# A change to a kernel

A Trainium2 kernel in raw Bass. Each change is traced through the code before it is run; then its result is given, and at the end why.

## The inputs

From the reference program:

~~~python
D_MODEL = 1024
BATCH = 1
SEQ = 256
DEPTH = 2
PLE_DIM = 256
CHUNK = 128
EPS = 1e-6
N_BRANCH = 2
M_HEADS = 4
M_QK = 128
M_V = 256
M_INNER = M_HEADS * M_V
S_INNER = 2 * D_MODEL
S_HEADDIM = 64
S_HEADS = S_INNER // S_HEADDIM
S_GROUPS = 4
S_STATE = 128
S_CONV = 4
S_CONV_DIM = S_INNER + 2 * S_GROUPS * S_STATE
D_FF = 2816
SPLIT_SIZES = (M_HEADS * M_QK, M_HEADS * M_QK, M_INNER, M_INNER, M_HEADS, M_HEADS,
               S_INNER, S_CONV_DIM, S_HEADS, N_BRANCH * D_MODEL)
D_IN = 2 * M_HEADS * M_QK + 2 * M_INNER + 2 * M_HEADS + S_INNER + S_CONV_DIM + S_HEADS + N_BRANCH * D_MODEL
kernel_name = "hybrid_mlstm_ssd_macaron_trunk"
~~~

The reference program's inputs, by name, type and shape:

~~~text
x: float32 [1, 256, 1024]
p: float32 [2, 1, 256, 256]
g_ffn1: float32 [2, 1024]
w1_ffn1: float32 [2, 1024, 2816]
w3_ffn1: float32 [2, 1024, 2816]
w2_ffn1: float32 [2, 2816, 1024]
g_mix: float32 [2, 1024]
w_in: float32 [2, 1024, 10280]
b_igate: float32 [2, 4]
b_fgate: float32 [2, 4]
g_mlstm_head: float32 [2, 4, 256]
conv_w: float32 [2, 4, 3072]
conv_b: float32 [2, 3072]
dt_bias: float32 [2, 32]
a_log: float32 [2, 32]
d_skip: float32 [2, 32]
g_ssm_out: float32 [2, 2048]
w_branch_a: float32 [2, 1024, 1024]
w_branch_b: float32 [2, 2048, 1024]
w_out: float32 [2, 1024, 1024]
g_ffn2: float32 [2, 1024]
w1_ffn2: float32 [2, 1024, 2816]
w3_ffn2: float32 [2, 1024, 2816]
w2_ffn2: float32 [2, 2816, 1024]
g_ple: float32 [2, 1024]
w_ple_gate: float32 [2, 1024, 1024]
w_ple: float32 [2, 256, 1024]
g_final: float32 [1024]
~~~

## The kernel

This version passes the check below. Parts that the changes do not touch are left out, as marked.

~~~python
from contextlib import ExitStack
import concourse.bass as bass
from concourse import mybir
F32 = mybir.dt.float32
F32R = mybir.dt.float32r
BF16 = mybir.dt.bfloat16
ALU = mybir.AluOpType
ACT = mybir.ActivationFunctionType
AX_X = mybir.AxisListType.X
P = 128
EPS = 1e-6
RING = 3
def trunk(nc, T, out):
    DEPTH, D, FF = T["w1_ffn1"].shape
    S = T["x"].shape[1]
    CH = 128
    NC = S // CH
    D_IN = T["w_in"].shape[2]
    MH = T["b_igate"].shape[1]
    MV = T["g_mlstm_head"].shape[2]
    MQK = 128
    SH = T["dt_bias"].shape[1]
    SI = T["g_ssm_out"].shape[1]
    HP = SI // SH
    SCONV, CDIM = T["conv_w"].shape[1:]
    NG = 4
    EH = SH // NG
    PLE = T["p"].shape[3]
    KD = D // P
    NP = 2 * P
    FT = FF // NP
    assert NC == 2 and MH == NG and MV == 2 * P and EH * HP == 4 * P and PLE == 2 * P and S == NP
    assert D_IN == 2 * MH * MQK + 2 * MH * MV + 2 * MH + SI + CDIM + SH + 2 * D
    C_Q, C_K = 0, MH * MQK
    C_V = 2 * MH * MQK
    C_O = C_V + MH * MV
    C_IF = C_O + MH * MV
    C_Z = C_IF + 2 * MH
    C_X = C_Z + SI
    C_B = C_X + SI
    C_C = C_B + NG * P
    C_DT = C_X + CDIM
    C_G = C_DT + SH
    U_FFN = 3 * FT
    GU = 9
    BC, QK, X01, X23, V, Z0, Z1, O, GA = range(GU)
    K_MIX = U_FFN
    K_GB = K_MIX + NG * GU
    K_MERGE = K_GB + 4
    K_OUT = K_MERGE + 12
    K_FFN2 = K_OUT + 4
    K_PLE = K_FFN2 + U_FFN
    NU = K_PLE + 4
    NE = NG * GU + 4
    assert NU % RING == 0 and GU % RING == 0 and U_FFN % RING == 0 and FT % 2 == 1
    ctx = ExitStack()
    with ctx:
        top = [nc.sbuf_base + 64 if isinstance(nc.sbuf_base, int) else 1024]
        top[0] = (top[0] + 63) // 64 * 64
        def at(name, shape, dt, off):
            n = 1
            for d in shape[1:]:
                n *= d
            n *= 2 if dt == BF16 else 4
            return nc.alloc_sbuf_tensor_at(name, shape, dt, offset=off), off + (n + 31) // 32 * 32
        def sb(name, shape, dt=F32):
            t, top[0] = at(name, shape, dt, top[0])
            return t
# ... lines 69 to 78 left out
        U_HI, U_LO = (u_hi, u_hi, ha_hi, ha_hi), (u_lo, u_lo, ha_lo, ha_lo)
# ... lines 80 to 111 left out
        gcw = sb("gcw", [P, SCONV, 6])
        gcb = sb("gcb", [P, 6])
# ... lines 114 to 132 left out
        xcv, a = at("xcv", [P, 4, S], F32, a)
        bcv, a = at("bcv", [P, 2, S], F32, a)
        R, _ = at("R", [P, 2, 2, 2, P], F32R, a)
        cs, a = at("cs", [P, EH, P], F32, a)
# ... lines 137 to 148 left out
        st, a = at("st", [P, EH * HP], F32, a)
        xin, a = at("xin", [P, 2, 2, S + 3], F32, a)
        zth, a = at("zth", [P, 2, S], F32, a)
        vtok, a = at("vtok", [P, NC, 258], F32, a)
# ... lines 153 to 182 left out
        r_f, a5 = at("r_f", [MH, S], F32, a5)
        r_b, a5 = at("r_b", [MH, S], F32, a5)
        r_w, a5 = at("r_w", [MH, S], F32, a5)
        r_m, a5 = at("r_m", [MH, S], F32, a5)
        r_x, a5 = at("r_x", [MH, 6, P], F32, a5)
        assert a5 <= late_end
        top_all = max(a, a2, a3, a4, a5)
        assert top_all <= nc.sbuf_usable_end
        bank = [ctx.enter_context(nc.psum_tensor(f"bank{i}", [P, 512], F32)) for i in range(8)]
        def two(b):
            return bank[b][:, :].rearrange("p (m s) -> p m s", m=2)
        def half(q):
            return slice(q * (D // 2), (q + 1) * (D // 2))
        def chunk(c):
            return slice(c * P, (c + 1) * P)
        def four(x):
            return x[:, :, :].rearrange("p a b -> p (a b)").rearrange("p (k m) -> p k m", k=4)
        def rows(x):
            return x[:, :, :].rearrange("p a b -> p (a b)").rearrange("p (k m) -> p k m", k=2)
        names = """up0_done h1T_done res_done uT_done gate_done y_out_ready rB_ready z_tanh o_tanh gate_tanh evac par_ready rdiag_ready rB_done ydiag_ready yB_done yB_ready wsm_hi_ready wsm_ready pre_row_ready pre_ready acs_exp cs_ready y_done ysum_ready
            gtk_ready w_raw0 w_raw1 w_raw2 w_hi w_lo unit_done const_ready in_loaded par_loaded
            wsm_loaded p_loaded out_stored rows_done par_tr h_ready sq_ready var_ready rms_ready
             u_hi_ready u_lo_ready silu_done prod_done h1_hi_ready h1_ready small_done x_abs sp_exp
            dA_ready ea_ready cum_done cum_exp row_tr row_ready row_back tok_ready r_built seg_done exp_done
            conv_done tanh_done cv_ready scores_done d_ready p_exp pm_ready sct_ready cb_done cbm_done
            btok_ready m_ready xtr_done xw_ready heads_done cst_ready num0_ready yi_done im_done st_ready
            inter_ready num1_ready nsq_ready hvar_ready hrms_ready hn_ready hnT_done y_ready zth_ready
            ha32_ready ha_hi_ready ha_ready group_ready group_free ysq_ready yb_hi_ready yb_ready yss_done
            yvar_ready yrms_ready merge_read mrg_ready m_hi_ready m_lo_ready ple_tanh pt_done pt_ready pp_done
            pp_ready g_fin_loaded row_bcast dve_chain pool_chain""".split()
        sem = {n: ctx.enter_context(nc.semaphore(n)) for n in names}
        w_raw = [sem["w_raw0"], sem["w_raw1"], sem["w_raw2"]]
        block = ctx.enter_context(nc.Block())
        class Chain:
            def __init__(self, eng, s):
                self.eng, self.s, self.n = eng, s, 0
            def add(self, ins):
                ins.then_inc(self.s, 1)
                self.n += 1
            def wait(self):
                if self.n:
                    self.eng.wait_ge(self.s, self.n)
            def clear(self):
                if self.n:
                    self.eng.wait_ge(self.s, self.n)
                    self.eng.sem_clear(self.s)
                self.n = 0
        @block.sync
        def _(sp):
            def load(k, slot, src, dst, lay):
                sp.wait_ge(sem["w_lo"], lay * NU + k + 1)
                n = src.shape[1] // 2
                sp.dma_start(dst[:, 0:n], src[:, 0:n]).then_inc(w_raw[slot], 16)
                sp.dma_start(dst[:, n:], src[:, n:]).then_inc(w_raw[slot], 16)
            def cols(w, lay, c0, slot):
                src = w[lay].rearrange("(k p) m -> p k m", p=P)[:, :, c0:c0 + NP]
                return src, raw[slot][:, :, :]
            def dcols(w, lay, c0, slot):
                src = w[lay].rearrange("(k p) m -> p k m", p=P)[:, :, bass.ds(c0, NP)]
                return src, raw[slot][:, :, :]
            def wide(k, w, lay, rows0, c0):
                slot = k % RING
                sp.wait_ge(sem["w_lo"], lay * NU + k + 1)
                src = w[lay].rearrange("(k p) m -> p k m", p=P)[:, rows0:rows0 + 4, c0:c0 + 512]
                dst = four(raw[slot])
                sp.dma_start(dst[:, 0:2], src[:, 0:2]).then_inc(w_raw[slot], 16)
                sp.dma_start(dst[:, 2:4], src[:, 2:4]).then_inc(w_raw[slot], 16)
            def pair(k, slot, w1, w3, lay, rows0, c0):
                sp.wait_ge(sem["w_lo"], lay * NU + k + 1)
                dst = four(raw[slot])
                for i, w in enumerate((w1, w3)):
                    src = w[lay].rearrange("(k p) m -> p k m", p=P)[:, rows0:rows0 + 4, bass.ds(c0, NP)]
                    sp.dma_start(dst[:, :, i * NP:(i + 1) * NP], src).then_inc(w_raw[slot], 16)
            def tall(k, slot, w, lay, j):
                src = w[lay, bass.ds(j * NP, NP), :].rearrange("(k p) m -> p k m", p=P)
                load(k, slot, src, rows(raw[slot]), lay)
            def ffn(k0, w1, w3, w2, lay):
                for r in range(2):
                    pair(k0 + r, (k0 + r) % RING, w1, w3, lay, 4 * r, 0)
                for j in range(FT - 1):
                    a, b, c = [(k0 + 2 + r) % RING for r in range(3)]
                    pair(k0 + 2 + j * 3, a, w1, w3, lay, 0, (j + 1) * NP)
                    pair(k0 + 3 + j * 3, b, w1, w3, lay, 4, (j + 1) * NP)
                    tall(k0 + 4 + j * 3, c, w2, lay, j)
                tall(k0 + U_FFN - 1, (k0 + U_FFN - 1) % RING, w2, lay, FT - 1)
            W = T["w_in"]
# ... lines 269 to 273 left out
                    def two_cols(p, ca):
                        s = (K_MIX + p) % RING
                        wv = W[lay].rearrange("(k p) m -> p k m", p=P)
                        sp.wait_ge(sem["w_lo"], lay * NU + g * GU + (K_MIX + p + 1))
                        sp.dma_start(raw[s][:, :, 0:P], wv[:, :, bass.ds(ca, P)]).then_inc(w_raw[s], 16)
                        sp.dma_start(raw[s][:, :, P:NP], wv[:, :, bass.ds(ca + NG * P, P)]).then_inc(w_raw[s], 16)
                    def one(p, c):
                        s = (K_MIX + p) % RING
                        load(K_MIX + g * GU + p, s, *dcols(W, lay, c, s), lay)
# ... lines 283 to 314 left out
        def _(pool):
# ... lines 316 to 331 left out
            ch.clear()
            def power(n, ready, src, done, dst):
                pool.wait_ge(sem[ready], n)
                g_.tensor_tensor(dst, src, m_half[:, :].broadcast_to([P, dst.shape[1]]), ALU.pow).then_inc(sem[done], 1)
            def row_norm(n):
                power(n + 1, "var_ready", var[:, :], "rms_ready", rms[:, :])
            for lay in range(DEPTH):
                row_norm(lay * 4)
                row_norm(lay * 4 + 1)
                with nc.gpsimd.Fori(0, NG) as g:
                    G = pool.snap(lay * NG + g)
# ... lines 343 to 349 left out
                    g_.tensor_copy(gdk[:, :], dcol[:, bass.ds(g * 4, 4)])
                    g_.tensor_copy(ghn[:, :], par[:, bass.ds(g * 2 + 136, 2)]).then_inc(sem["group_ready"], 1)
                    for c in range(NC):
                        for b in range(4):
# ... lines 354 to 362 left out
                        if c == 0:
                            pool.wait_ge(sem["tok_ready"], lay * 2 + 2)
                            g_.tensor_copy(gtk[:, :].unsqueeze(2), tokc[:, :, bass.ds(g, 1)]).then_inc(sem["gtk_ready"], 1)
                    pool.wait_ge(sem["p_exp"], G + 1)
                    g_.tensor_tensor(pm[:, :, :], pm[:, :, :], tri_le[:, :].unsqueeze(1).broadcast_to([P, NC, P]),
                                     ALU.mult).then_inc(sem["pm_ready"], 1)
                    pool.wait_ge(sem["cbm_done"], G + 1)
                    for c in range(NC):
                        pool.wait_ge(sem["exp_done"], G * 4 + (2 * c + 2))
# ... lines 372 to 388 left out
        def _(act):
# ... lines 390 to 403 left out
            def hi(lay, k, k3, slot):
                act.wait_ge(w_raw[slot], (lay * (NU // RING) + k3 + 1) * 32)
                act.wait_ge(sem["unit_done"], lay * NU + k + 1)
                a_.activation(whi[slot][:, :, :], raw[slot][:, :, :], ACT.Copy).then_inc(sem["w_hi"], 1)
            def shi(lay, k):
                lay, k = lay + k // NU, k % NU
                if lay < DEPTH:
                    hi(lay, k, k // RING, k % RING)
            def features(lay, n, c, order):
                N = lay * 4 + n
                for q in range(2):
                    act.wait_ge(sem["uT_done"], N * 4 + 2 * c + q + 1)
                    for k in range(4 * q, 4 * q + 4):
                        a_.activation(U_HI[n][:, k, chunk(c)], bank[order[2 * c + q]][:, chunk(k % 4)], ACT.Copy,
                                      scale=par[:, 144 + 8 * n + k:145 + 8 * n + k]).then_inc(sem["u_hi_ready"], 1)
            def mean_square(lay, n, c):
                N = lay * 4 + n
                for q in range(2):
                    act.wait_ge(sem["h_ready"], N * 4 + (4 if c else 2 if n % 4 else 3))
                    if N + c:
                        act.wait_ge(sem["sq_ready"], N * 4 + 2 * c + q - 1)
                    a_.activation(squares[:, q, :], h[:, c, half(q)], ACT.Square, scale=(2 if n == 3 else 1) * D ** -0.5,
                                  accum_out=msq[:, q, c:c + 1]).then_inc(sem["sq_ready"], 1)
            def norm(lay, n, order, weights):
                features(lay, n, 0, order)
                if n == 1:
                    features(lay, n, 1, order)
                    weights()
                    mean_square(lay, n, 0)
                else:
                    weights()
                    mean_square(lay, n, 0)
                    features(lay, n, 1, order)
                mean_square(lay, n, 1)
            def row_scale(lay, n):
                act.wait_ge(sem["rB_done"], lay + 1)
                a_.activation(rB[:, :], bank[6][:, S:2 * S], ACT.Copy).then_inc(sem["rB_ready"], 1)
            def ffn(lay, f, k0):
                F = lay * 2 + f
                def silu(done_sem, done_value, c, b):
                    act.wait_ge(sem[done_sem], done_value)
                    a_.activation(sa[:, c, :], bank[6 - 2 * b + c][:, 0:NP], ACT.Silu,
                                  scale=rms[:, c:c + 1]).then_inc(sem["silu_done"], 1)
                def h1_high(n, b):
                    act.wait_ge(sem["h1T_done"], n)
                    a_.activation(h1_hi[b][:, :, :], two(6 - 2 * b), ACT.Copy).then_inc(sem["h1_hi_ready"], 1)
# ... lines 450 to 456 left out
                    def sh(r):
                        k = k0 + 4 + 3 * b + r
                        hi(lay, k + jj * 6, k // RING + jj * 2, k % RING)
                    sh(0)
                    h1_high(F * FT + j + 1, b)
                    sh(1)
                    silu("up0_done", F * FT + j + 2, 0, 1 - b)
                    silu("unit_done", lay * NU + jj * 6 + (3 * b + k0 + 3 + RING + 1), 1, 1 - b)
                    if last:
                        h1_high(F * FT + FT, 0)
                    sh(2)
                with nc.scalar.Fori(0, (FT - 3) // 2) as jj:
                    block(jj, 0)
                    block(jj, 1)
                block((FT - 3) // 2, 0)
                block((FT - 3) // 2, 1, last=True)
                norm(lay, 2 * f + 1, (4, 5, 6, 7), lambda: shi(lay, k0 + U_FFN + 1))
            def groups(lay):
                def body(g, first):
                    G = act.snap(lay * NG + g)
                    def step(p):
                        k = K_MIX + p + 2
                        hi(lay, g * GU + k, g * (GU // RING) + k // RING, k % RING)
                    def scaled(p):
                        act.wait_ge(sem["evac"], lay * NE + g * GU + (p + RING + 1))
                    def tanh_conv(i, dst):
                        act.wait_ge(sem["conv_done"], G * 3 + (i + 1))
                        a_.activation(cth[:, :, :], dst, ACT.Tanh).then_inc(sem["tanh_done"], 1)
                    def decay(c):
                        for b in range(2):
                            act.wait_ge(sem["seg_done"], G * 8 + (4 * c + 2 * b + 4))
                            a_.activation(seg[:, c, 4 * b:4 * b + 4, :],
                                          bank[4 + 2 * c + b][:, :].rearrange("p (e t) -> p e t", e=4),
                                          ACT.Exp).then_inc(sem["exp_done"], 1)
                    def decay_from_start():
                        for b in range(2):
                            act.wait_ge(sem["seg_done"], G * 8 + 10)
                            a_.activation(cs[:, 4 * b:4 * b + 4, :], bank[4 + b][:, :].rearrange("p (e t) -> p e t", e=4),
                                          ACT.Exp).then_inc(sem["acs_exp"], 1)
                    def score_exp():
                        act.wait_ge(sem["d_ready"], G + 1)
                        a_.activation(pm[:, :, :], pm[:, :, :], ACT.Exp, scale=-1.0).then_inc(sem["p_exp"], 1)
                    step(0)
                    step(1)
                    if first:
                        row_scale(lay, 1)
                    tanh_conv(0, bcv[:, :, :])
                    if first:
                        act.wait_ge(sem["x_abs"], lay + 1)
                        a_.activation(sp_b[:, :, :], sp_a[:, :, :], ACT.Exp, scale=-1.0).then_inc(sem["sp_exp"], 1)
                        act.wait_ge(sem["row_bcast"], 1)
                        a_.activation(e_a[:, :], row_all[:, lay, 40:72], ACT.Exp).then_inc(sem["ea_ready"], 1)
                    step(2)
                    if not first:
                        decay(0)
                    step(3)
                    if first:
                        act.wait_ge(sem["cum_done"], lay + 1)
                        a_.activation(w_end[:, :], bank[7][:, 0:SH], ACT.Exp).then_inc(sem["cum_exp"], 1)
                        decay(0)
                        act.wait_ge(sem["row_back"], lay + 1)
                        tk = bank[6][:, 0:24].rearrange("p (a h) -> p a h", a=6)
                        a_.activation(tokc[:, 0:2, :], tk[:, 0:2, :], ACT.Copy).then_inc(sem["tok_ready"], 1)
                        a_.activation(tokc[:, 2:6, :], tk[:, 2:6, :], ACT.Exp).then_inc(sem["tok_ready"], 1)
                        tanh_conv(1, xcv[:, 0:2, :])
                    else:
                        tanh_conv(1, xcv[:, 0:2, :])
                        score_exp()
                        decay(1)
                        decay_from_start()
                    step(4)
                    if first:
                        score_exp()
                    tanh_conv(2, xcv[:, 2:4, :])
                    if first:
                        decay(1)
                        decay_from_start()
                    act.wait_ge(sem["gtk_ready"], G + 1)
                    act.wait_ge(sem["cbm_done"], G + 1)
                    a_.activation(ktok[:, :], bank[5][:, 384:512], ACT.Copy, scale=gtk[:, 5:6])
                    a_.activation(btok[:, :], bank[5][:, 256:384], ACT.Copy).then_inc(sem["btok_ready"], 1)
                    step(5)
                    scaled(Z0)
                    a_.activation(zth[:, :, :], zs[:, 0:2, :], ACT.Tanh, scale=0.5).then_inc(sem["z_tanh"], 1)
                    step(6)
                    act.wait_ge(sem["heads_done"], G + 1)
                    a_.activation(cst[:, 0:257], bank[3][:, 0:257], ACT.Copy).then_inc(sem["cst_ready"], 1)
                    a_.activation(num[:, 0, 0:257], bank[4][:, 0:257], ACT.Copy).then_inc(sem["num0_ready"], 1)
                    step(7)
                    scaled(Z1)
                    act.wait_ge(sem["zth_ready"], G * 2 + 1)
                    a_.activation(zth[:, :, :], zs[:, 2:4, :], ACT.Tanh, scale=0.5).then_inc(sem["z_tanh"], 1)
                    act.wait_ge(sem["im_done"], G + 1)
                    a_.activation(inter[:, 0:257], bank[3][:, 0:257], ACT.Copy, scale=gtk[:, 4:5]).then_inc(sem["inter_ready"], 1)
                    act.wait_ge(sem["yi_done"], G + 1)
                    a_.activation(st[:, :], bank[4][:, :], ACT.Copy).then_inc(sem["st_ready"], 1)
                    act.wait_ge(sem["num1_ready"], G + 1)
                    for c in range(NC):
                        squares = (pm, scT)[c][:, :, :].rearrange("p a b -> p (a b)")
                        i = a_.activation(squares, num[:, c, 0:MV], ACT.Square, accum_out=nss[:, c:c + 1])
                    i.then_inc(sem["nsq_ready"], 1)
                    step(8)
                    scaled(O)
                    a_.activation(osg[:, :, :], osg[:, :, :], ACT.Tanh, scale=0.5).then_inc(sem["o_tanh"], 1)
                    act.wait_ge(sem["ha32_ready"], G + 1)
                    a_.activation(ha_hi[:, bass.ds(g * 2, 2), :], osg[:, :, :], ACT.Copy).then_inc(sem["ha_hi_ready"], 1)
                    act.wait_ge(sem["y_ready"], G + 1)
                    a_.activation(zs[:, :, :], y_feat[:, bass.ds(g * 4, 4), :], ACT.Square).then_inc(sem["ysq_ready"], 1)
                    scaled(GA)
                    a_.activation(gate_a[:, bass.ds(g * 2, 2), :], gate_a[:, bass.ds(g * 2, 2), :], ACT.Tanh,
                                  scale=0.5).then_inc(sem["gate_tanh"], 1)
                body(0, True)
                with nc.scalar.Fori(1, NG) as g:
                    body(g, False)
            for lay in range(DEPTH):
# ... lines 572 to 585 left out
                for q in range(4):
                    shi(lay, K_GB + q + 2)
                    for t in range(4 * q, 4 * q + 4):
                        i = a_.activation(yb_hi[:, t, :], y_feat[:, t, :], ACT.Copy, scale=par[:, 120 + t:121 + t])
                    i.then_inc(sem["yb_hi_ready"], 1)
                    act.wait_ge(sem["evac"], lay * NE + (NG * GU + q + RING + 1))
                    a_.activation(gate_b[:, 2 * q:2 * q + 2, :], gate_b[:, 2 * q:2 * q + 2, :], ACT.Tanh, scale=0.5)\
                        .then_inc(sem["gate_tanh"], 1)
                act.wait_ge(sem["yB_done"], lay + 1)
# ... lines 595 to 615 left out
                def gate(done_sem, done_value, c, q):
                    act.wait_ge(sem[done_sem], done_value)
                    a_.activation(gate_t[c][:, :], bank[2 * c + q][:, :], ACT.Tanh, scale=rms[:, c:c + 1])\
                        .then_inc(sem["ple_tanh"], 1)
# ... lines 620 to 640 left out
        def _(dve):
# ... lines 642 to 651 left out
            def lo(lay, k, slot):
                dve.wait_ge(sem["w_hi"], lay * NU + k + 1)
                v_.tensor_tensor(wlo[slot][:, :, :], raw[slot][:, :, :], whi[slot][:, :, :].bitcast(F32),
                                 ALU.subtract).then_inc(sem["w_lo"], 1)
            def slo(lay, k):
                lay, k = lay + k // NU, k % NU
                if lay < DEPTH:
                    lo(lay, k, k % RING)
            def done(lay, k):
                dve.wait_ge(sem["unit_done"], lay * NU + k + (RING + 1))
            def scale_column(sums, scale, ready):
                for c in range(NC):
                    ch.add(v_.scalar_tensor_tensor(out=mdiag[:, c, :], in0=sums[:, c * P:(c + 1) * P], scalar=scale,
                                                   in1=ident[:, :], op0=ALU.mult, op1=ALU.mult,
                                                   accum_out=var[:, c:c + 1]))
                ch.wait()
                v_.tensor_scalar(var[:, :], var[:, :], EPS, None, ALU.add).then_inc(sem[ready], 1)
            def scale_diagonal(ready):
                for c in range(NC):
                    i = v_.tensor_scalar(rdiag[:, c, :], ident[:, :], rms[:, c:c + 1], None, ALU.mult)
                i.then_inc(sem[ready], 1)
            def variance(lay, n):
                N = lay * 4 + n
                dve.wait_ge(sem["sq_ready"], N * 4 + 4)
                v_.scalar_tensor_tensor(out=var[:, :], in0=msq[:, 0, :], scalar=(4 if n == 3 else 1) * EPS, in1=msq[:, 1, :],
                                        op0=ALU.add, op1=ALU.add).then_inc(sem["var_ready"], 1)
            def low(lay, n, c, order):
                N = lay * 4 + n
                for k in range(KD):
                    dve.wait_ge(sem["u_hi_ready"], N * 16 + c * KD + k // 4 * 4 + 4)
                    v_.scalar_tensor_tensor(out=U_LO[n][:, k, chunk(c)], in0=bank[order[2 * c + k // 4]][:, chunk(k % 4)],
                                            scalar=par[:, 144 + 8 * n + k:145 + 8 * n + k],
                                            in1=U_HI[n][:, k, chunk(c)].bitcast(F32), op0=ALU.mult, op1=ALU.subtract)\
                        .then_inc(sem["u_lo_ready"], 1)
            def residual(c, q):
                v_.scalar_tensor_tensor(out=h[:, c, half(q)], in0=bank[2 * c + q][:, :], scalar=0.5, in1=h[:, c, half(q)],
                                        op0=ALU.mult, op1=ALU.add).then_inc(sem["h_ready"], 1)
# ... lines 689 to 701 left out
            def row_scale(lay, n):
                variance(lay, n)
                dve.wait_ge(sem["rms_ready"], lay * 4 + n + 1)
                scale_diagonal("rdiag_ready")
            def by_token(x):
                return x.unsqueeze(1).broadcast_to([P, 2, S])
            def ffn(lay, f, k0):
                F = lay * 2 + f
                def product(n, done_sem, done_value, c, b):
                    dve.wait_ge(sem[done_sem], done_value)
                    dve.wait_ge(sem["silu_done"], n)
                    v_.scalar_tensor_tensor(out=h1f[:, c, :], in0=bank[6 - 2 * b + c][:, NP:2 * NP], scalar=rms[:, c:c + 1],
                                            in1=sa[:, c, :], op0=ALU.mult, op1=ALU.mult).then_inc(sem["prod_done"], 1)
                def h1_low(n, b):
                    dve.wait_ge(sem["h1_hi_ready"], n)
                    v_.tensor_tensor(h1_lo[b][:, :, :], two(6 - 2 * b), h1_hi[b][:, :, :].bitcast(F32),
                                     ALU.subtract).then_inc(sem["h1_ready"], 1)
# ... lines 719 to 724 left out
                def block(jj, b, last=False):
                    j = jj * 2 + b
                    k = k0 + 4 + 3 * b
                    lo(lay, jj * 6 + k, k % RING)
                    h1_low(F * FT + j + 1, b)
                    lo(lay, jj * 6 + (k + 1), (k + 1) % RING)
                    product(F * FT * 2 + j * 2 + 3, "up0_done", F * FT + j + 2, 0, 1 - b)
                    product(F * FT * 2 + j * 2 + 4, "unit_done", lay * NU + jj * 6 + (3 * b + k0 + 3 + RING + 1), 1, 1 - b)
                    if last:
                        h1_low(F * FT + FT, 0)
                    lo(lay, jj * 6 + (k + 2), (k + 2) % RING)
# ... lines 736 to 802 left out
                ch.add(v_.scalar_tensor_tensor(out=r_x[:, 2:4, :], in0=r_b[:, :].rearrange("p (c t) -> p c t", c=NC),
                                               scalar=-1.0, in1=r_m[:, :].rearrange("p (c t) -> p c t", c=NC),
                                               op0=ALU.mult, op1=ALU.subtract))
                ch.add(v_.tensor_scalar(r_x[:, 4, :], r_m[:, P:], m_start[:, :], -1.0, ALU.subtract, ALU.mult))
                ch.add(v_.tensor_scalar(r_x[:, 5, :], r_w[:, 0:P], r_m[:, P - 1:P], None, ALU.subtract))
                v_.tensor_tensor(M4[:, :, :], r_m[:, :].unsqueeze(1).broadcast_to([MH, MH, S]),
                                 ident[0:MH, 0:MH].unsqueeze(2).broadcast_to([MH, MH, S]),
                                 ALU.mult).then_inc(sem["row_ready"], 1)
            def groups(lay):
                v_.memset(xin[:, :, :, 0:3], 0.0)
                ch.add(v_.memset(vtok[:, :, MV:MV + 1], 1.0))
                def body(g, first):
                    G = dve.snap(lay * NG + g)
                    def step(p):
                        k = K_MIX + p + 2
                        lo(lay, g * GU + k, k % RING)
                    def unit_done(p):
                        dve.wait_ge(sem["unit_done"], lay * NU + g * GU + (K_MIX + p + RING + 1))
                    def evac(p, dst):
                        unit_done(p)
                        v_.tensor_tensor(dst, two(p % 3), by_token(rB[:, :]), ALU.mult).then_inc(sem["evac"], 1)
                    def taken(p):
                        dve.wait_ge(sem["evac"], lay * NE + g * GU + (p + RING + 1))
                    def conv(i, buf, tiles, dst):
                        for j in range(SCONV):
                            for q, t in enumerate(tiles):
                                src = xin[:, buf, q, j:j + S]
                                if j == 0:
                                    ins = v_.tensor_scalar(dst[:, q, :], src, gcw[:, 0, t:t + 1], gcb[:, t:t + 1],
                                                           ALU.mult, ALU.add)
                                else:
                                    ins = v_.scalar_tensor_tensor(out=dst[:, q, :], in0=src, scalar=gcw[:, j, t:t + 1],
                                                                  in1=dst[:, q, :], op0=ALU.mult, op1=ALU.add)
                                if j < SCONV - 1 or q == 0:
                                    ch.add(ins)
                                else:
                                    ins.then_inc(sem["conv_done"], 1)
                            if j < SCONV - 1:
                                ch.wait()
                    def silu(i, dst):
                        dve.wait_ge(sem["tanh_done"], G * 3 + (i + 1))
                        v_.scalar_tensor_tensor(out=dst, in0=cth[:, :, :], scalar=1.0, in1=dst,
                                                op0=ALU.add, op1=ALU.mult).then_inc(sem["cv_ready"], 1)
                    heads = bass.ds(g * EH, EH)
                    def per_head(col):
                        return col.unsqueeze(2).broadcast_to([P, EH, HP])
                    def split_heads(x):
                        return x.rearrange("p (e d) -> p e d", e=EH)
                    def distances():
                        dve.wait_ge(sem["gtk_ready"], G + 1)
                        dve.wait_ge(sem["scores_done"], G + 1)
                        for c in range(NC):
                            i = v_.tensor_scalar(pm[:, c, :], bank[3][:, S + c * P:S + (c + 1) * P], gtk[:, c:c + 1],
                                                 0.0, ALU.subtract, ALU.max)
                        i.then_inc(sem["d_ready"], 1)
                    def mask_cb():
                        dve.wait_ge(sem["cb_done"], G + 1)
                        v_.tensor_tensor(cbm[:, :, :], bank[5][:, 0:S].rearrange("p (c t) -> p c t", c=NC),
                                         tri_le[:, :].unsqueeze(1).broadcast_to([P, NC, P]), ALU.mult)\
                            .then_inc(sem["cbm_done"], 1)
                    def weigh_scores():
                        dve.wait_ge(sem["pm_ready"], G + 1)
                        v_.tensor_tensor(scT[:, :, :], pm[:, :, :], bank[3][:, 0:S].rearrange("p (c t) -> p c t", c=NC),
                                         ALU.mult).then_inc(sem["sct_ready"], 1)
                    step(0)
                    step(1)
                    if first:
                        row_scale(lay, 1)
                        dve.wait_ge(sem["rB_ready"], lay + 1)
                        dve.wait_ge(sem["small_done"], lay + 1)
                        v_.tensor_tensor(pre_row[:, :], bank[7][0:40, 0:S], rB[0:40, :], ALU.mult)\
                            .then_inc(sem["pre_row_ready"], 1)
                    dve.wait_ge(sem["group_ready"], G + 1)
                    evac(BC, xin[:, 0, :, 3:])
                    taken(BC)
                    conv(0, 0, (0, 1), bcv[:, :, :])
                    unit_done(QK)
                    v_.scalar_tensor_tensor(out=qT[:, :], in0=bank[1][:, 0:S], scalar=MQK ** -0.5, in1=rB[:, :],
                                            op0=ALU.mult, op1=ALU.mult)
                    v_.tensor_tensor(kT[:, :], bank[1][:, S:2 * S], rB[:, :], ALU.mult).then_inc(sem["evac"], 1)
                    silu(0, bcv[:, :, :])
                    if first:
                        softplus_gates(lay)
                        step(2)
                        gate_rows(lay)
                    else:
                        step(2)
                        distances()
                    step(3)
                    evac(X01, xin[:, 1, :, 3:])
                    taken(X01)
                    conv(1, 1, (2, 3), xcv[:, 0:2, :])
                    silu(1, xcv[:, 0:2, :])
                    if not first:
                        weigh_scores()
                    else:
                        distances()
                    evac(X23, xin[:, 0, :, 3:])
                    taken(X23)
                    conv(2, 0, (4, 5), xcv[:, 2:4, :])
                    unit_done(V)
                    for c in range(NC):
                        i = v_.tensor_scalar(vtok[:, c, 0:MV], bank[1][:, c * MV:(c + 1) * MV], rms[:, c:c + 1],
                                             None, ALU.mult)
                    i.then_inc(sem["evac"], 1)
                    silu(2, xcv[:, 2:4, :])
                    if first:
                        weigh_scores()
# ... lines 911 to 1062 left out
                def gated(n, c, q):
                    dve.wait_ge(sem["ple_tanh"], n)
                    ch.add(v_.scalar_tensor_tensor(out=gate_t[c][:, :], in0=gate_t[c][:, :], scalar=1.0,
                                                   in1=p_proj[:, c, half(q)], op0=ALU.add, op1=ALU.mult))
                    ch.wait()
                    v_.tensor_tensor(h[:, c, half(q)], gate_t[c][:, :], h[:, c, half(q)], ALU.add).then_inc(sem["h_ready"], 1)
# ... lines 1069 to 1094 left out
        def _(pe):
            mm = nc.tensor.matmul
            def weights(lay, k):
                pe.wait_ge(sem["w_lo"], lay * NU + k + (RING + 1))
            def zero_bank(b):
                mm(bank[b][:, :], zeros[:, :], zeros[:, :].unsqueeze(1).broadcast_to([P, 4, P]), start=True,
                   stop=False, skip_group_check=True)
# ... lines 1102 to 1114 left out
            def tok(slot, b, xh, xl, between=None):
                for c in range(NC):
                    if c and between:
                        between()
                    o = bank[b][:, c * NP:(c + 1) * NP]
                    cs = slice(c * P, (c + 1) * P)
                    for k in range(KD):
                        mm(o, xh[:, k, cs], whi[slot][:, k, :], start=(k == 0), stop=False)
                        mm(o, xh[:, k, cs], wlo[slot][:, k, :], start=False, stop=False)
                        i = mm(o, xl[:, k, cs], whi[slot][:, k, :], start=False, stop=(k == KD - 1))
                i.then_inc(sem["unit_done"], 1)
            def transposed(N, c, q, b, ready):
                pe.wait_ge(sem["h_ready"], N * 4 + ready)
                for t in range(4):
                    ins = nc.tensor.transpose(bank[b][:, chunk(t)], h[:, c, (4 * q + t) * P:(4 * q + t + 1) * P], ident[:, :])
                ins.then_inc(sem["uT_done"], 1)
            def across(o, xh, xl, wh, wl, start, stop):
                mm(o, xh, wh, start=start, stop=False, skip_group_check=True)
                mm(o, xh, wl, start=False, stop=False, skip_group_check=True)
                return mm(o, xl, wh, start=False, stop=stop, skip_group_check=True)
            def wide(slot, b, c, x2, rows0, start, stop, ready=None):
                for k in range(4):
                    if ready is not None:
                        pe.wait_ge(sem["u_lo_ready"], ready + c * KD + rows0 + k + 1)
                    i = across(bank[b][:, :], x2[0][:, rows0 + k, chunk(c)], x2[1][:, rows0 + k, chunk(c)],
                               four(whi[slot])[:, k, :], four(wlo[slot])[:, k, :],
                               start and k == 0, stop and k == 3)
                return i
            def tall(slot, c, q, xh, xl, start, stop):
                for k in range(2):
                    i = across(bank[2 * c + q][:, :], xh[:, k, chunk(c)], xl[:, k, chunk(c)],
                               rows(whi[slot])[:, k, half(q)], rows(wlo[slot])[:, k, half(q)],
                               start and k == 0, stop and k == 1)
                return i
            def norm_rows(lay, n):
                pe.wait_ge(sem["rdiag_ready"], lay + 1)
                for c in range(NC):
                    ins = mm(bank[6][:, S + c * P:S + (c + 1) * P], ones[:, :], rdiag[:, c, :], start=True, stop=True)
                ins.then_inc(sem["rB_done"], 1)
            def ffn(lay, f, k0):
                F = lay * 2 + f
                N = lay * 4 + 2 * f
                s = [(k0 + r) % RING for r in range(3)]
                x2 = (U_HI[2 * f], U_LO[2 * f])
                def down(slot, b, c, q, stop=False):
                    return tall(slot, c, q, h1_hi[b], h1_lo[b], False, stop)
                def h1_transposed(n, b):
                    pe.wait_ge(sem["prod_done"], n)
                    for k in range(2):
                        for c in range(NC):
                            i = nc.tensor.transpose(bank[6 - 2 * b][:, k * S + c * P:k * S + (c + 1) * P],
                                                    h1f[:, c, k * P:(k + 1) * P], ident[:, :])
                    i.then_inc(sem["h1T_done"], 1)
# ... lines 1168 to 1212 left out
            def small(lay):
                pe.wait_ge(sem["wsm_ready"], lay + 1)
                for k in range(KD):
                    for q, (w, x) in enumerate(((wsm_hi, u_hi), (wsm_hi, u_lo), (wsm_lo, u_hi))):
                        i = mm(bank[7][0:40, 0:S], w[:, k, :], x[:, k, :], start=(k + q == 0), stop=(k == KD - 1 and q == 2))
                i.then_inc(sem["small_done"], 1)
            def small_back(lay):
                pe.wait_ge(sem["pre_row_ready"], lay + 1)
                for c in range(NC):
                    i = mm(bank[7][:, c * 40:(c + 1) * 40], pre_row[:, c * P:(c + 1) * P], ident[0:40, 0:40],
                           start=True, stop=True)
                i.then_inc(sem["pre_ready"], 1)
            def gates(lay):
                pe.wait_ge(sem["dA_ready"], lay + 1)
                mm(bank[7][:, 0:SH], tri_gt[:, :], dA[:, 0, :], start=True, stop=True).then_inc(sem["cum_done"], 1)
                for c in range(NC):
                    nc.tensor.transpose(bank[6][0:MH, c * P:(c + 1) * P], pre[:, c, 0:MH], ident[:, :])
                    i = nc.tensor.transpose(bank[6][0:MH, S + c * P:S + (c + 1) * P], spx[:, c, 0:MH], ident[:, :])
                i.then_inc(sem["row_tr"], 1)
            def gates_back(lay):
                pe.wait_ge(sem["row_ready"], lay + 1)
                for r in range(6):
                    i = mm(bank[6][:, r * MH:(r + 1) * MH], r_x[:, r, :], ident[0:MH, 0:MH], start=True, stop=True)
                i.then_inc(sem["row_back"], 1)
            def groups(lay):
                def body(g, first):
                    G = pe.snap(lay * NG + g)
                    def unit(p, kind):
                        weights(lay, g * GU + (K_MIX + p))
                        pe.wait_ge(sem["evac"], lay * NE + g * GU + (p + 1))
                        kind((K_MIX + p) % RING, p % 3, u_hi, u_lo)
                    def evac(p):
                        pe.wait_ge(sem["evac"], lay * NE + g * GU + (p + RING + 1))
                    def segments(c, half):
                        for b in (2 * half, 2 * half + 1):
                            pe.wait_ge(sem["r_built"], G * 8 + (4 * c + b + 1))
                            todo = [(4 + 2 * c + half, tri_gt_r)]
                            if c == 1:
                                pe.wait_ge(sem["exp_done"], G * 4 + (half + 1))
                                todo.append((4 + half, ones_r))
                            for bk, w in todo:
                                for q in range(2):
                                    i = mm(bank[bk][:, (b % 2) * S:(b % 2 + 1) * S], w[:, :],
                                           R[:, b % 2, q, :, :], start=(q == 0), stop=(q == 1))
                            i.then_inc(sem["seg_done"], 1)
                    def cb():
                        pe.wait_ge(sem["cv_ready"], G * 3 + 1)
                        pe.wait_ge(sem["acs_exp"], G * 2 + 2)
                        for c in range(NC):
                            cs_ = slice(c * P, (c + 1) * P)
                            mm(bank[5][:, cs_], bcv[:, 0, cs_], bcv[:, 1, cs_], start=True, stop=True)
                        nc.tensor.transpose(bank[5][:, 256:384], bcv[:, 0, 0:P], ident[:, :])
                        nc.tensor.transpose(bank[5][:, 384:512], kT[:, 0:P], ident[:, :]).then_inc(sem["cb_done"], 1)
                    def scores():
                        for c in range(NC):
                            cs_ = slice(c * P, (c + 1) * P)
                            mm(bank[3][:, cs_], kT[:, cs_], qT[:, cs_], start=True, stop=True)
                        mm(bank[3][:, S:2 * S], ones[0:MH, :], M4[:, bass.ds(g, 1), :].rearrange("p a b -> p (a b)"),
                           start=True, stop=True).then_inc(sem["scores_done"], 1)
                    if first:
                        transposed(lay * 4 + 1, 1, 0, 6, 4)
# ... lines 1274 to 1301 left out
                    unit(Z0, feat)
                    pe.wait_ge(sem["sct_ready"], G + 1)
                    pe.wait_ge(sem["btok_ready"], G + 1)
                    evac(V)
                    mm(bank[3][:, 0:257], ktok[:, :], vtok[:, 0, 0:257], start=True, stop=True)
                    mm(bank[4][:, 0:257], scT[:, 0, :], vtok[:, 0, 0:257], start=True, stop=True)
                    mm(bank[5][:, 0:257], scT[:, 1, :], vtok[:, 1, 0:257], start=True, stop=True)\
                        .then_inc(sem["heads_done"], 1)
                    pe.wait_ge(sem["cv_ready"], G * 3 + 3)
                    pe.wait_ge(sem["exp_done"], G * 4 + 4)
                    for c in range(NC):
# ... lines 1313 to 1354 left out
            for lay in range(DEPTH):
# ... lines 1356 to 1383 left out
                def out_unit(i, c, q, start=False, stop=False):
                    return tall((K_OUT + i) % RING, c, q, u_hi[:, 2 * i:2 * i + 2, :], u_lo[:, 2 * i:2 * i + 2, :], start, stop)
                def out_ready(i):
                    weights(lay, K_OUT + i)
                    pe.wait_ge(sem["m_lo_ready"], lay * 4 + i + 1)
# ... lines 1389 to 1428 left out
                N = lay * 4 + 3
# ... lines 1430 to 1448 left out
_INS = ["x", "p", "g_ffn1", "w1_ffn1", "w3_ffn1", "w2_ffn1", "g_mix", "w_in", "b_igate", "b_fgate", "g_mlstm_head",
        "conv_w", "conv_b", "dt_bias", "a_log", "d_skip", "g_ssm_out", "w_branch_a", "w_branch_b", "w_out", "g_ffn2",
        "w1_ffn2", "w3_ffn2", "w2_ffn2", "g_ple", "w_ple_gate", "w_ple", "g_final"]
def kernel(**inputs):
# ... lines 1453 to 1458 left out
    for name in _INS:
        a = _np.ascontiguousarray(inputs[name])
        arrays[f"in_{name}_dram"] = a
        tensors[name] = nc.dram_tensor(f"in_{name}_dram", a.shape, _mybir.dt.from_np(a.dtype),
                                       kind="ExternalInput").ap()
    out = nc.dram_tensor("out_0_dram", inputs["x"].shape, _mybir.dt.float32, kind="ExternalOutput").ap()
# ... lines 1465 to 1468 left out
~~~

## The check

Each version is built for the chip and then run in the instruction-level simulator with its race detector on. The run must end, and the outputs must be finite and agree with the reference within bounds. A version can fail by a data race, a semaphore race, a deadlock, NaN or inf, wrong values, a read of memory that it has not written, or a refusal by the build. The simulator fills memory that was never written with NaN and refuses most reads of bytes that still belong to an earlier tile. The race detector takes semaphore waits and drains, with what follows from them, as order. Queue order serves between TensorE's matmuls and transposes, except in the row-tile case below; on another engine it does not order a compute instruction's write after an earlier compute instruction's read, whatever the distance. It also counts as data races, when nothing orders them, two engines on one PSUM bank and 32-partition quadrant, reads included; two matmuls from different row tiles of one tiling mode into one bank and quadrant; and two Pool instructions in which different Q7 cores both read or both write the same 16 partitions, the cores being counted from each operand's start partition. A wait on an engine's compute instruction covers its earlier compute instructions. Most reads of SBUF or PSUM bytes last written under another tensor's name are refused, padding included.

## Change 1, to the kernel above

~~~diff
--- before.py
+++ after.py
@@ -204,7 +204,7 @@
             wsm_loaded p_loaded out_stored rows_done par_tr h_ready sq_ready var_ready rms_ready
              u_hi_ready u_lo_ready silu_done prod_done h1_hi_ready h1_ready small_done x_abs sp_exp
             dA_ready ea_ready cum_done cum_exp row_tr row_ready row_back tok_ready r_built seg_done exp_done
-            conv_done tanh_done cv_ready scores_done d_ready p_exp pm_ready sct_ready cb_done cbm_done
+            tap_done conv_done tanh_done cv_ready scores_done d_ready p_exp pm_ready sct_ready cb_done cbm_done
             btok_ready m_ready xtr_done xw_ready heads_done cst_ready num0_ready yi_done im_done st_ready
             inter_ready num1_ready nsq_ready hvar_ready hrms_ready hn_ready hnT_done y_ready zth_ready
             ha32_ready ha_hi_ready ha_ready group_ready group_free ysq_ready yb_hi_ready yb_ready yss_done
@@ -479,6 +479,13 @@
                         hi(lay, g * GU + k, g * (GU // RING) + k // RING, k % RING)
                     def scaled(p):
                         act.wait_ge(sem["evac"], lay * NE + g * GU + (p + RING + 1))
+                    def first_tap(i, p, buf, t0, dst):
+                        scaled(p)
+                        act.wait_ge(sem["group_ready"], G + 1)
+                        for q in range(2):
+                            ins = a_.activation(dst[:, q, :], xin[:, buf, q, 0:S], ACT.Identity,
+                                                bias=gcb[:, t0 + q:t0 + q + 1], scale=gcw[:, 0, t0 + q:t0 + q + 1])
+                        ins.then_inc(sem["tap_done"], 1)
                     def tanh_conv(i, dst):
                         act.wait_ge(sem["conv_done"], G * 3 + (i + 1))
                         a_.activation(cth[:, :, :], dst, ACT.Tanh).then_inc(sem["tanh_done"], 1)
@@ -497,9 +504,13 @@
                         act.wait_ge(sem["d_ready"], G + 1)
                         a_.activation(pm[:, :, :], pm[:, :, :], ACT.Exp, scale=-1.0).then_inc(sem["p_exp"], 1)
                     step(0)
-                    step(1)
                     if first:
+                        step(1)
                         row_scale(lay, 1)
+                        first_tap(0, BC, 0, 0, bcv)
+                    else:
+                        first_tap(0, BC, 0, 0, bcv)
+                        step(1)
                     tanh_conv(0, bcv[:, :, :])
                     if first:
                         act.wait_ge(sem["x_abs"], lay + 1)
@@ -509,6 +520,7 @@
                     step(2)
                     if not first:
                         decay(0)
+                        first_tap(1, X01, 1, 2, xcv[:, 0:2, :])
                     step(3)
                     if first:
                         act.wait_ge(sem["cum_done"], lay + 1)
@@ -518,6 +530,7 @@
                         tk = bank[6][:, 0:24].rearrange("p (a h) -> p a h", a=6)
                         a_.activation(tokc[:, 0:2, :], tk[:, 0:2, :], ACT.Copy).then_inc(sem["tok_ready"], 1)
                         a_.activation(tokc[:, 2:6, :], tk[:, 2:6, :], ACT.Exp).then_inc(sem["tok_ready"], 1)
+                        first_tap(1, X01, 1, 2, xcv[:, 0:2, :])
                         tanh_conv(1, xcv[:, 0:2, :])
                     else:
                         tanh_conv(1, xcv[:, 0:2, :])
@@ -527,6 +540,7 @@
                     step(4)
                     if first:
                         score_exp()
+                    first_tap(2, X23, 0, 4, xcv[:, 2:4, :])
                     tanh_conv(2, xcv[:, 2:4, :])
                     if first:
                         decay(1)
@@ -824,15 +838,12 @@
                     def taken(p):
                         dve.wait_ge(sem["evac"], lay * NE + g * GU + (p + RING + 1))
                     def conv(i, buf, tiles, dst):
-                        for j in range(SCONV):
+                        dve.wait_ge(sem["tap_done"], G * 3 + (i + 1))
+                        for j in range(1, SCONV):
                             for q, t in enumerate(tiles):
                                 src = xin[:, buf, q, j:j + S]
-                                if j == 0:
-                                    ins = v_.tensor_scalar(dst[:, q, :], src, gcw[:, 0, t:t + 1], gcb[:, t:t + 1],
-                                                           ALU.mult, ALU.add)
-                                else:
-                                    ins = v_.scalar_tensor_tensor(out=dst[:, q, :], in0=src, scalar=gcw[:, j, t:t + 1],
-                                                                  in1=dst[:, q, :], op0=ALU.mult, op1=ALU.add)
+                                ins = v_.scalar_tensor_tensor(out=dst[:, q, :], in0=src, scalar=gcw[:, j, t:t + 1],
+                                                              in1=dst[:, q, :], op0=ALU.mult, op1=ALU.add)
                                 if j < SCONV - 1 or q == 0:
                                     ch.add(ins)
                                 else:
~~~

### Trace

1. The diff, in order.
 - Names: adds the semaphore `tap_done`.
 - ScalarE helper `first_tap(i, p, buf, t0, dst)`: waits `evac` through `scaled(p)`, waits `group_ready`, reads `xin[:, buf, q, 0:S]`, `gcw` and `gcb`, writes `dst`, and increments `tap_done` once per call.
 - ScalarE head of the body: for `first`, `step(1)`, `row_scale`, then `first_tap(0, ...)` into `bcv`. Otherwise `first_tap(0, ...)` and then `step(1)`.
 - ScalarE, not first: `first_tap(1, X01, ...)` after `decay(0)` and before `step(3)`.
 - ScalarE, first: `first_tap(1, ...)` after the two `tok_ready` activations, before `tanh_conv(1)`.
 - ScalarE, both: `first_tap(2, X23, ...)` before `tanh_conv(2)`.
 - VectorE `conv`: drops the j = 0 tap, waits `tap_done >= G*3 + (i+1)`, and runs j = 1..3.

2. Arithmetic and legality of the moved tap. ScalarE computes func(scale*in + bias), and the Trainium skill says that scale and bias may be per-partition [128,1] pointers. `gcw[:, 0, t:t+1]` and `gcb[:, t:t+1]` are [P,1] in SBUF. Identity gives gcw0*x + gcb, which is the removed `ALU.mult, ALU.add`. Tile indices: t0 = 0, 2, 4 with q = 0, 1 match `(0, 1)`, `(2, 3)`, `(4, 5)`; buffers 0, 1, 0 match too. The operands are legal.

3. `tap_done` counts. Group 0 of layer 0 has G = 0: calls 0, 1, 2 bring it to 1, 2, 3, and `conv` waits for 1, 2, 3. Group 1 waits for 4, 5, 6; the last group, G = 7, for 22, 23, 24. Each call increments on its second activation, and the ScalarE queue is strict FIFO, with a wait covering earlier instructions. The numbers agree.

4. Do the new ScalarE writes race with old readers of `bcv` or `xcv`? The former j = 0 write followed `evac(...)` and `taken(...)` on VectorE. `scaled(p)` waits for that same evac value, `lay*NE + g*GU + (p+RING+1)`, so ScalarE inherits every wait VectorE had met by then. VectorE's later `in1=dst` read follows its `tap_done` wait. Rewriting `xin` buffer 0 at `evac(X23, xin[:, 0, :, 3:])` follows conv(0)'s `tap_done` wait, hence tap 0's read. The zero columns `xin[..., 0:3]` come from the memset earlier on VectorE, which the evac wait covers. These are ordered.

5. Group 0, ScalarE against VectorE. ScalarE runs `step(0)`, `step(1)`, `row_scale`, then waits for BC's evac. VectorE runs `step(0)`, `step(1)`, `row_scale`, `pre_row`, `group_ready`, `evac(BC, ...)`. Both of its steps are fed by high parts already issued. Tap 0 goes through, conv(0) finishes, and `tanh_conv(0)` follows. For X01, ScalarE has issued `step(2)` and `step(3)` before `first_tap(1)`, so VectorE's `step(3)` and `evac(X01, ...)` are reachable. For X23, VectorE passes from `silu(1)` through `distances()` to `evac(X23, ...)`; `score_exp` needs `d_ready`, which `distances()` gives earlier. Parts of softplus_gates and gate_rows are left out, but their ScalarE partners in the body have not moved ahead of anything they need. Group 0 shows no new cycle.

6. Group 1, the first trip of `Fori(1, NG)`, lay = 0, g = 1. Write K for `K_MIX`. ScalarE `step(0)` calls `hi` with k = 9 + K + 2 = K + 11, so `w_hi` reaches K + 12. Next in ScalarE's program comes `first_tap(0, BC, 0, 0, bcv)`, and only after it `step(1)`. Its first line is `scaled(p)`: `evac >= 0 + 9 + (0 + 3 + 1)` = 13.

7. Who brings `evac` to 13? PE's `unit` needs `evac >= p+1` for its first units, so three increments exist up front, consistent with `taken(BC)` waiting for 4 in group 0 after BC's evac. With 3 + 9 = 12 by the end of group 0, 13 is BC's evac of group 1, made by VectorE's `evac(BC, xin[:, 0, :, 3:])`. The initial increments lie in left-out lines, but the unchanged `taken(BC)` uses the same value to mean precisely that this evac has landed.

8. What does VectorE do before that evac in group 1? Its body reads `step(0)`, `step(1)`, `if first: ...`, `dve.wait_ge(sem["group_ready"], G + 1)`, `evac(BC, ...)`. `step(1)` calls `lo` with k = 9 + K + 3 = K + 12, and `lo` begins `dve.wait_ge(sem["w_hi"], lay * NU + k + 1)`, that is `w_hi >= K + 13`.

9. Can `w_hi` reach K + 13 without ScalarE's `step(1)`? It is incremented by the activation inside `hi`, one per weight unit in unit order. After `step(0)` it stands at K + 12. The next `hi` in ScalarE order is `step(1)` with k = K + 12, and it sits behind `first_tap(0)`. Could a left-out line run a `hi` earlier? The body is printed whole from `step(0)` to `step(8)`, and each step issues just one unit: k = 9g + K + 2 ... 9g + K + 10. The former group ended at K + 10, so nothing is ahead.

10. The cycle is closed: ScalarE waits for `evac` 13; VectorE, which would make it, waits in `step(1)` for `w_hi` K + 13; ScalarE makes that only after its tap. A strict FIFO queue cannot pass the waiting instruction. The swap presumably aims to use the fact that `step(1)` itself waits for `unit_done` of BC, but VectorE's own `step(1)` was not moved behind `evac(BC, ...)`.

11. The remaining place has the same shape. In the not-first branch `first_tap(1, X01, ...)` precedes ScalarE `step(3)`, while VectorE runs `step(3)` before `evac(X01, ...)`: a second cycle, never reached. `first_tap(2)` follows `step(4)`, and VectorE prints no step between `step(3)` and `evac(X23, ...)`, so that one is free.

12. Weighing: the values, operand rules and memory order hold up. The hang between ScalarE and VectorE at BC of group 1 in layer 0 does not depend on timing, and no race was found before it. The forecast is a deadlock in the first trip of the group loop.

Verdict before the run: it deadlocks (chance of passing: 3 in 100).

### Result

The version deadlocked.

~~~text
DeadlockException: Deadlock detected!
simulate(): machine quiescent with 14 timeline(s) still parked — deadlock:
  Core 0: DVE waits for ACT, ACT waits for DVE.
  The program has branches, so an instruction said to be still to come may never run.
  Core 0: DVE is stuck at I-3372 (TensorTensor, kernel.py:668): w_hi (Sem129) is 45 and must be >= 46. ACT I-1670 (Activation, kernel.py:407) adds 1 on each pass of its loop, and ACT is stuck in that loop at I-1675; 99 more instructions would add to it.
  Core 0: ACT is stuck at I-1675 (RegisterAlu, just before kernel.py:486): evac (Sem110) is 12 and must be >= 13. DVE I-3377 (TensorTensor, kernel.py:837) would add 1, but comes 3 instructions after I-3372, where DVE is stuck; 34 more instructions would add to it.
  Core 0: SP is stuck at I-307 (DMACopy, kernel.py:235): w_lo (Sem130) is 48 and must be >= 49. DVE I-3368 (TensorTensor, kernel.py:668) adds 1 on each pass of its loop, and DVE is stuck in that loop at I-3372; 99 more instructions would add to it.
~~~

## Trying a fix

Step 10 found this cycle: DVE's `w_hi` 45 of 46 is K + 12 of K + 13, with K = 33, and ACT's `evac` 12 of 13 is BC's. ScalarE's steps must precede the taps, as VectorE's precede the evacs; step 11's twin at X01 needs the same.

~~~diff
--- before.py
+++ after.py
@@ -510,6 +510,6 @@
                         first_tap(0, BC, 0, 0, bcv)
                     else:
+                        step(1)
                         first_tap(0, BC, 0, 0, bcv)
-                        step(1)
                     tanh_conv(0, bcv[:, :, :])
                     if first:
@@ -521,6 +521,7 @@
                     if not first:
                         decay(0)
+                    step(3)
+                    if not first:
                         first_tap(1, X01, 1, 2, xcv[:, 0:2, :])
-                    step(3)
                     if first:
                         act.wait_ge(sem["cum_done"], lay + 1)
~~~

ScalarE now issues `step(1)` and `step(3)` before waiting for BC and X01, so VectorE gets each `w_hi` before its evac. Counts and space stay the same. The remaining risk is tap 2: V's evac now follows ScalarE's `decay_from_start`, and left-out PE lines order the segments. PE's printed `evac(V)` wait comes after `unit(Z0, feat)`, so a hidden cycle is unlikely. Chance of passing: 88 in 100.

The patched version passed the check.

The run confirms that the patched order ends, with no race and with values in bounds; it was not run on a chip. It cures the fault and gives up only the issue of taps 0 and 1 before `step(1)` and `step(3)` in later groups. The second hunk was not tested alone. "V's evac now follows ScalarE's `decay_from_start`" is false for group 0: there `decay_from_start()` comes after `tanh_conv(2)`. Calling a hidden cycle unlikely rested partly on left-out PE lines.

## Why change 1 failed

The deciding rule is queue order: each engine meets its waits in program order, so a wait must not stand ahead of an increment that its own producer needs first. Before the change, `tanh_conv(0)` and `tanh_conv(1)` waited only behind `step(1)` and `step(3)`. A chip would hang too: neither wait can be met before the other, and the Trainium skill's hang guide names an unsatisfiable set of semaphore waits as a usual cause.

The trace in hindsight. The forecast was right, and steps 8 to 10 decided it. Step 7 inferred the three starting increments, which lie in left-out lines, from the printed waits; the reported `evac` count bears them out. Step 5 passed group 0 partly over left-out lines in `softplus_gates` and `gate_rows`; the same count shows that all nine evacs of group 0 ran. The second cycle in step 11 was not reached, and the patched version does not have it.

To carry over. When work moves to another engine together with a wait on the first engine's result, list each semaphore that the first engine needs before making that result, directly or through another engine, and check that the waiting engine issues its share of them ahead of the new wait, separately in the first and the looped body.
